# A change to a kernel

A Trainium2 kernel in raw Bass. Each change is traced through the code before it is run; then its result is given, and at the end why.

## The inputs

From the reference program:

~~~python
D_MODEL = 1024
BATCH = 1
SEQ = 256
DEPTH = 2
D_POOL = D_MODEL // 2
POOL_WINDOWS = (2, 4, 8, 16)
N_POOL_GROUPS = len(POOL_WINDOWS)
POOL_GROUP = D_POOL // N_POOL_GROUPS
D_ATTN = D_MODEL // 2
HEAD_DIM = 64
N_HEADS = D_ATTN // HEAD_DIM
DILATED_PATTERNS = ((128, 1), (512, 4), (2048, 16))
Q_BLOCK = 128
D_IN = D_POOL + 3 * D_ATTN
D_FF = 2816
N_EXPERTS = 8
TOP_K = 2
D_FF_EXPERT = 3584
EPS = 1e-6
N_DENSE = (DEPTH + 1) // 2
N_MOE = DEPTH // 2
D_MIX = D_MODEL
N_HEADS_A = 4
N_HEADS_B = 4
N_HEADS_C = D_MIX // HEAD_DIM - N_HEADS_A - N_HEADS_B
ROPE_DIM = HEAD_DIM // 4
ROPE_THETA = 500000.0
MOBA_BLOCK = 256
MOBA_TOPK = 3
DSA_TOPK = 256
IDX_HEADS = 8
IDX_DIM = 64
N_MOD = 9
RMS_EPS = 1e-6
NEG = -1e30
D_IN_2 = sum(SPLIT_SIZES)
_drawn_inputs = setup_inputs
def setup_inputs(seed=0):
    out = dict(first_inputs(seed))
    for name, value in second_inputs(seed + 1).items():
        if name != "x":
            out[name + "_2"] = value
    return out
def setup_inputs(seed=0):
    import zlib
    import numpy as np
    out = dict(_drawn_inputs(seed))
    spreads = {}
    factors = {'b_ada_2': 2.671, 'norm_g_2': 2.771, 'qk_g_2': 8.0, 'out_g_2': 4.263}
    for name, (base, spread) in spreads.items():
        noise = np.random.default_rng([zlib.crc32(name.encode()), seed]).standard_normal(out[name].shape)
        drawn = base * np.exp(spread * noise) if base else spread * noise
        out[name] = __import__('jax').numpy.asarray(drawn.astype(out[name].dtype))
    for name, factor in factors.items():
        out[name] = (out[name] * factor).astype(out[name].dtype)
    return out
~~~

## The kernel

This version passes the check below. Parts that the changes do not touch are left out, as marked.

~~~python
from contextlib import ExitStack
import concourse.bass as bass
import numpy as np
from concourse import mybir
P = 128
T = 256
D = 1024
KB = D // P
TT = T // P
D_FF = 2816
D_FFX = 3584
NE = 8
# ... lines 13 to 24 left out
CAP = 112
# ... lines 26 to 34 left out
F_ORDER = (8, 9, 10, 11, 12, 0, 1, 2, 3, 4, 5, 6, 7, 13, 17, 14, 18, 15, 19, 16, 20)
# ... lines 36 to 39 left out
FX = D_FFX // P
# ... lines 41 to 51 left out
HEAD_AT = {n: i for i, n in enumerate(HEADS)}
SECOND_AT = {n: i for i, n in enumerate(n for n in HEADS if HEADS[n] in FFN_STAGE)}
# ... lines 54 to 56 left out
FINAL_BANK = 3
# ... lines 58 to 63 left out
for _n, _w in (("ident", P), ("headmean", P), ("rot", P), ("after", P),
               ("cmask0", P), ("cmask1", T),
               ("lmult0", P), ("lmult1", T), ("strict", T + P), ("barred", T + P), ("cos", T), ("sin", T),
               ("invcnt", 4 * 16), ("iota", NE), ("slots", CAP)):
# ... lines 68 to 78 left out
def build(nc, x_in, wstream, astream, crow, wpool, wrouter, vectors, consts, out):
# ... lines 80 to 85 left out
    with ctx:
        def sb(name, shape, dtype=fp32):
            return ctx.enter_context(nc.sbuf_tensor(name, shape, dtype))
        def sem(name):
            return ctx.enter_context(nc.semaphore(name))
# ... lines 91 to 93 left out
        xT = sb("xT", [P, KB, T])
        hT = sb("hT", [P, KB, T])
        cat = hT
        a_parts = sb("a_parts", [P, 2, KB, T], fp32r)
        a_hi, a_lo = a_parts[:, 0], a_parts[:, 1]
        sq = sb("sq", [P, KB, T])
        proj = sb("proj", [P, 21, T])
# ... lines 101 to 105 left out
        spare = proj[:, 0:6, :].rearrange("p k t -> p (k t)")
        st_l = [proj[:, 8:13, :].rearrange("p k t -> p (k t)")[:, j * (T + P):(j + 1) * (T + P)] for j in range(3)]
        st_l += [spare[:, 0:T + P]]
        sm2 = (sm, sq[:, 4:8, :])
# ... lines 110 to 112 left out
        o_sq = sq[:, 0:2, :], proj[:, 6:8, :]
        relu_l = branch[:, 4 * T:12 * T].rearrange("p (b t) -> p b t", b=8)
        select = (sb("select0", [P, P]), sq[:, 3, :])
# ... lines 116 to 119 left out
        norm_s = pT[:, 0:2, :, :].rearrange("p a k t -> p a (k t)")
        sg, hid = sm[:, 0:2, :], sm[:, 2:4, :]
        hid_hi = sb("hid_hi", [P, 2, T], fp32r)
        hid_lo = sb("hid_lo", [P, 2, T], fp32r)
        ytok = proj[:, 0:2 * NE, :].rearrange("p (t j k) c -> p t j (k c)", t=TT, j=2)
        diag, gate = proj[:, 2 * NE, :], proj[:, 2 * NE + 1, :]
        place, gplace = (sq[:, i, :].rearrange("p (t c) -> p t c", t=TT) for i in range(2))
        scatter = sq[:, 2, :]
        logit_row = sq[0:NE, 3, :]
        rows = sq[:, 4:8, :].rearrange("p k t -> p (k t)")
        zeros = branch[:, 0:D]
        ada_w = proj[:, 0:ADA_SLOTS * D // T, :].rearrange("p k t -> p (k t)").rearrange(
            "p (s n) -> p s n", s=ADA_SLOTS)
        silu_row = vtok[:, 0, 0:D]
        htok = vtok[:, :, 0:D]
        up_hi, up_lo = w_hi[:, :, 0:2 * D], w_lo[:, :, 0:2 * D]
        he_hi, he_lo = (w[:, :, 2 * D:3 * D].rearrange("p b (k c) -> p b k c", k=KB) for w in (w_hi, w_lo))
        ye = pT[:, :, :, :].rearrange("p a t c -> p (a t c)")
# ... lines 138 to 141 left out
        slot_rows = nc.dram_tensor("slot_rows", (NE * CAP, D), fp32).ap()
        slot_out = nc.dram_tensor("slot_out", (NE * CAP, D), fp32).ap()
# ... lines 144 to 149 left out
        ones = sb("ones", [P, P])
        cst = sb("cst", [P, N_CONST])
        vec = sb("vec", [P, N_VEC])
        wp = proj[:, 16:20, :].rearrange("p (g h) (i f) -> p (g h i) f", g=4, i=2)
# ... lines 154 to 160 left out
        ps = ctx.enter_context(nc.psum_tensor("ps", [P, 8, 512], fp32))
        Y = ps[:, 0:4, :].rearrange("p b (h t) -> p (b h) t", h=2)
        SS = ps[:, 6, :]
# ... lines 164 to 180 left out
        const_set = sem("const_set")
        x_ready = sem("x_ready")
        sq_ready = sem("sq_ready")
        ss_ready = sem("ss_ready")
# ... lines 185 to 190 stand in the diff
        second_lo = sem("second_lo")
        pair_ready = sem("pair_ready")
        head_hi = sem("head_hi")
        head_lo = sem("head_lo")
# ... lines 195 to 238 left out
        ye_out = sem("ye_out")
# ... lines 240 to 260 left out
        xdown_done = sem("xdown_done")
        ye_ready = sem("ye_ready")
        ys_ready = sem("ys_ready")
        ys_added = sem("ys_added")
# ... lines 265 to 312 left out
        PIECES = CAP // PIECE
        ALL_IN = 16 * PIECES
# ... lines 315 to 329 left out
        for tiles in IN_TILES:
            units = []
            for i, (kind, j) in enumerate(tiles):
# ... lines 333 to 346 left out
        def turned_p(u, i, kt):
            if u % 2 == 0:
                return pT[:, i, u % 4 // 2, :]
            return proj[:, i if u % 4 == 1 else (4, 5, 8, 9)[i], kt * P:(kt + 1) * P]
# ... lines 351 to 366 left out
            return (2, 4)[h] if h < 2 else (1, 0, 2)[(h - 2) % 3]
        def after_bank(h):
            return (5, 7)[h % 2]
        def weigh_bank(pair):
# ... lines 371 to 376 stand in the diff
            if HEADS[n] in FFN_STAGE:
                return slice(half * D, (half + 1) * D)
            cut = UP if n else TILE // 2
            return slice(half * cut, cut + half * (TILE - cut))
# ... lines 381 to 398 left out
        def _(sp):
# ... lines 400 to 414 left out
            sp.dma_start(xT[:, :, :], x_in).then_inc(x_loaded, 16)
# ... lines 416 to 431 left out
            for a, b in ((0, 6), (6, KB)):
                sp.wait_ge(x_ready, KB * 10 + b)
                sp.dma_start(out[:, a:b, :], xT[:, a:b, :]).then_inc(stored, 16)
            sp.wait_ge(stored, 32)
        @block.gpsimd
        def _(pool):
            nc.gpsimd.memset(ones[:, :], 1.0).then_inc(const_set, 1)
            nc.gpsimd.memset(win[0][:, :, 0:16], 0.0).then_inc(const_set, 1)
            nc.gpsimd.memset(win[1][:, :, 0:16], 0.0).then_inc(const_set, 1)
            nc.gpsimd.memset(upad[:, :, 0:16], 0.0).then_inc(const_set, 1)
            pool.wait_ge(const_set, 4)
# ... lines 443 to 449 stand in the diff
            def ada_first(g):
                at = g * ADA_PER
                for i in range(ADA_SLOTS):
                    if at:
# ... lines 454 to 462 left out
            def windows(m):
# ... lines 464 to 467 left out
                for i, step in enumerate((1, 2, 4, 8)):
                    dst = win[i % 2]
                    after(pool, "pool", nc.gpsimd.tensor_tensor(
                        dst[:, i:4, 16:16 + T], src[:, i:4, 16:16 + T],
                        src[:, i:4, 16 - step:16 - step + T], ALU.add))
                    after(pool, "pool", nc.gpsimd.tensor_scalar(
                        sq[:, i, 16:T], dst[:, i, 32:16 + T], 0.5 / step, None, ALU.mult))
                    after(pool, "pool", nc.gpsimd.tensor_tensor(
                        sq[:, i, 0:16], dst[:, i, 16:32], C("invcnt")[:, i * 16:(i + 1) * 16], ALU.mult))
                    src = dst
                nc.gpsimd.tensor_tensor(sq[:, 0:4, :], sq[:, 0:4, :], upad[:, :, 16:16 + T],
                                        ALU.subtract).then_inc(d_ready, 1)
            def ropes(m):
                n = len(PAIRS) * (m - 2)
                for i, (b, w) in enumerate(PAIRS):
                    pool.wait_ge(rot_ready, n + i + 1)
                    nc.gpsimd.tensor_tensor(proj[:, b:b + w, :], proj[:, b:b + w, :],
                                            C("cos").unsqueeze(1).broadcast_to([P, w, T]), ALU.mult)\
                        .then_inc(cos_ready, 1)
            def sticks(m):
                n = 8 * (m - 2)
                for h in range(8):
# ... lines 490 to 492 left out
                    nc.gpsimd.tensor_tensor(st_d[:, h % 4, 1, :], st_d[:, h % 4, 1, :],
                                            C("barred"), ALU.add).then_inc(barred_ready, 1)
            def zero_slots():
                nc.gpsimd.memset(zeros, 0.0).then_inc(zero_set, 1)
                pool.wait_ge(zero_set, 1)
                for e in range(1, NE):
                    pool.dma_start(slot_rows[e * CAP:(e + 1) * CAP, :], zeros[0:CAP, :]).then_inc(zero_rows, 16)
                pool.dma_start(slot_out[(NE - 1) * CAP:NE * CAP, :], zeros[0:CAP, :]).then_inc(zero_rows, 16)
            def zero_outputs():
                pool.wait_ge(zero_rows, 16 * NE)
                pool.dma_start(slot_out[0:(NE - 1) * CAP, :], slot_rows[CAP:NE * CAP, :]).then_inc(zero_outs, 16)
            def token_rows():
# ... lines 505 to 513 left out
                pool.wait_ge(ye_out, ALL_IN * (NE - 1))
# ... lines 515 to 530 left out
            windows(1)
            norm(3)
            token_rows()
            norm(5)
# ... lines 535 to 540 stand in the diff
            sticks(2)
            pool.wait_ge(as_ready, KB * (SPLIT_INPUTS.index("c2") + 1))
            row()
            ada_first(2)
# ... lines 545 to 554 left out
        def _(act):
# ... lines 556 to 558 left out
            def head(n, half, unused=True):
# ... lines 560 to 566 left out
                nc.scalar.activation(w_hi[:, q % 2, at], ring[:, STARTS[stage] % NS, at], ACT.Copy)\
# ... lines 568 to 571 left out
            def norm(n):
# ... lines 573 to 580 left out
                for k in range(KB):
                    if n:
                        act.wait_ge(x_ready, KB * (n - 1 - (n == 5)) + k + 1)
                    nc.scalar.activation(sq[:, k, :], xT[:, k, :], ACT.Square,
# ... lines 585 to 593 left out
                inverse_root(norm_s[:, 1, :], norm_s[:, 0, :], SS[:, 0:T],
# ... lines 595 to 600 left out
                if n in HEADS:
                    if n == 0:
                        head(n, 1)
                    act.sem_inc(hi_ready, 1 if HEADS[n] in FFN_STAGE else 2)
                if n < 3:
                    split_input(f"n{n}", hT, h_ready, KB * n)
                elif n >= 5:
                    for k in range(KB):
# ... lines 609 to 613 left out
                        nc.scalar.activation(a_hi[:, k, :], sq[:, k, :], ACT.Identity, bias=shift)\
                            .then_inc(ah_ready, 1)
                        if n == 5:
                            nc.scalar.activation(hT[:, k, :], xT[:, k, :], ACT.Square).then_inc(final_sq, 1)
# ... lines 618 to 623 left out
            def second(n, half):
# ... lines 625 to 628 left out
                return nc.scalar.activation(w_hi[:, q, at], ring[:, r, at], ACT.Copy)
            def split_input(name, src, ready, before):
                for k in range(KB):
                    act.wait_ge(ready, before + k + 1)
                    nc.scalar.activation(a_hi[:, k, :], src[:, k, :], ACT.Copy).then_inc(ah_ready, 1)
# ... lines 634 to 652 left out
            def in_copies(m, first=0, end=None):
                stage = IN_STAGE[m]
                for n, (i, kind, at, last) in list(enumerate(UNITS[m // 2]))[first:end]:
                    bank = unit_bank(m, n)
# ... lines 657 to 662 left out
                    else:
# ... lines 664 to 669 left out
                        nc.scalar.activation(dst, ps[:, bank, 0:T], ACT.Copy, scale=scale).then_inc(in_copied, 1)
# ... lines 671 to 707 left out
            def copy_turned(u):
# ... lines 709 to 721 left out
                nc.scalar.activation(dst, src, ACT.Copy).then_inc(pt_copied, 1)
# ... lines 723 to 726 left out
            def pooled(m):
                for j in range(2):
                    act.wait_ge(z_ready, 2 * m + j + 1)
                    nc.scalar.activation(cat[:, 2 * j:2 * j + 2, :],
                                         ps[:, 6 + j, :].rearrange("p (b t) -> p b t", b=2),
                                         ACT.Copy).then_inc(z_copied, 1)
                act.wait_ge(z_copied, 2 * (m + 1))
                nc.scalar.activation(sq[:, 0:4, :], cat[:, 0:4, :], ACT.Square).then_inc(csq_ready, 1)
            def first_root(m):
                act.wait_ge(css_ready, 2 * m + 1)
                inverse_root(proj[:, 14, :], proj[:, 14, :], SS[:, 0:T], V("eps"), 1.0 / 512).then_inc(cat_root, 1)
            def second_root(m):
                act.wait_ge(css_ready, 2 * m + 2)
                inverse_root(proj[:, 15, :], proj[:, 15, :], ps[:, 7, 0:T], V("eps"), 1.0 / 512).then_inc(cat_root, 1)
# ... lines 741 to 745 left out
            def cat_hi(m, part):
                for k in part:
                    act.wait_ge(cat_ready, KB * m + k + 1)
                    nc.scalar.activation(a_hi[:, k, :], cat[:, k, :], ACT.Copy).then_inc(ah_ready, 1)
# ... lines 750 to 803 left out
            def copy_sticks(m, pair):
                act.wait_ge(co_ready, 8 * (m - 2) + 2 * pair + 2)
                o = ps[:, weigh_bank(pair), 0:T]
                nc.scalar.activation(sq[:, 4 + pair, :], o, ACT.Square).then_inc(co_squares, 1)
                nc.scalar.activation(cat[:, 4 + pair, :], o, ACT.Copy).then_inc(co_copied, 1)
# ... lines 809 to 874 left out
            def ffn(f, n):
                base, stage = chunks_before(f), FFN_STAGE[f]
                q0, i0 = SPLITS[stage], STARTS[stage]
                def chunk(c, r=0, last=False):
# ... lines 879 to 897 left out
                    nc.scalar.activation(sm[:, c % 2::2, :], gu[:, :, T:2 * T], ACT.Copy).then_inc(gu_copied, 1)
                    if f == 2 and c == 0:
                        act.wait_ge(final_ss, 1)
                        inverse_root(norm_s[:, 0, :], norm_s[:, 0, :], ps[:, FINAL_BANK, 0:T], V("eps"), 1.0 / D)\
# ... lines 902 to 913 left out
            def up_hi_half(n, r, half):
                s, n_in = moe_tile(n)
                act.wait_ge(tile_in[s], r * (16 * FX // NS) + n_in)
                nc.scalar.activation(up_hi[:, n % 2, half * D:(half + 1) * D], ring[:, s, half * D:(half + 1) * D],
                                     ACT.Copy).then_inc(xup_hi, 1)
            def down_hi(n, r):
                s, n_in = moe_tile(n)
                act.wait_ge(down_in[s], r * (16 * FX // NS) + n_in)
                nc.scalar.activation(wd_hi[:, n % 2, :], ring[:, s, UP:TILE], ACT.Copy).then_inc(xdown_hi, 1)
# ... lines 923 to 927 left out
            def moe_wide():
                for _ in range(PIECES * (NE - 1)):
                    act.sem_inc(ye_out, 16)
# ... lines 931 to 937 left out
            def tokens(n_e, r, half, bank):
                act.wait_ge(xg_ready, r * 2 + (2 * n_e + half + 1))
                nc.scalar.activation(he_hi[:, n_e % 2, 4 * half:4 * half + 4, 0:CAP],
                                     ps[:, bank, 0:4 * CAP].rearrange("p (k c) -> p k c", k=4), ACT.Copy)\
                    .then_inc(xg_hi, 1)
            def moe_fast():
                def expert(n_e, r, last=False):
                    for c in range(FX):
# ... lines 946 to 948 left out
                        nc.scalar.activation(sg[0:CAP, n % 2, 0:P], ps[0:CAP, 4 + n % 2, 0:P], ACT.Silu)\
# ... lines 950 to 952 left out
                        if not (last and c == FX - 1):
                            act.wait_ge(xdown_done, r * FX + (n + 2))
                            down_hi(n + 1, r)
                        act.wait_ge(xturn_ready, r * FX + (n + 3))
                        nc.scalar.activation(hid_hi[:, n % 2, 0:CAP], ps[:, 6, 0:CAP], ACT.Copy)\
# ... lines 958 to 960 left out
                        if n_e and c < 2:
                            act.wait_ge(xdown_done, r * FX + (n_e * FX + 2))
                            if n_e > 1 and c == 0:
                                act.wait_ge(ye_out, ALL_IN * (n_e - 1))
                            nc.scalar.activation(ye[0:CAP, c * 512:(c + 1) * 512],
                                                 ps[0:CAP, 2 * ((n_e - 1) % 2) + c, :], ACT.Copy).then_inc(ye_ready, 1)
                        if n_e and 2 <= c < 2 + PIECES:
                            if c == 2:
                                act.wait_ge(ye_ready, 2 * n_e)
                                act.wait_ge(zero_outs, 16)
                            a = PIECE * (c - 2)
                            act.dma_start(slot_out[(n_e - 1) * CAP + a:(n_e - 1) * CAP + a + PIECE, :],
                                          ye[a:a + PIECE, :]).then_inc(ye_out, 16)
                        if not last and 10 <= c < 10 + PIECES:
# ... lines 975 to 979 left out
                            act.dma_start(rows[a:a + PIECE, :],
                                          slot_rows[(n_e + 1) * CAP + a:(n_e + 1) * CAP + a + PIECE, :])\
# ... lines 982 to 985 left out
                        if n_e == 0 and c == TURN + 1:
                            act.wait_ge(gp_ready, 1)
                            nc.scalar.activation(scatter[0:CAP, :], ps[0:CAP, 7, 0:T], ACT.Copy).then_inc(gp_copied, 1)
                expert(0, 0)
                for n_e in range(1, NE - 1):
                    expert(n_e, 0)
# ... lines 992 to 1000 stand in the diff
                act.wait_ge(wide_ready, 1)
                is_wide = nc.scalar.value_load(wide[0:1, 0:1], min_val=0, max_val=1)
                with nc.scalar.If(is_wide == 0):
                    moe_fast()
# ... lines 1005 to 1014 left out
            for i in range(4):
                act.wait_ge(ht_ready, i + 1)
                nc.scalar.activation(htok[:, i // 2, (i % 2) * 512:(i % 2 + 1) * 512], ps[:, 4 + i % 2, :],
                                     ACT.Copy).then_inc(ht_copied, 1)
# ... lines 1019 to 1030 left out
        def _(dve):
# ... lines 1032 to 1039 left out
            def norm(n):
# ... lines 1041 to 1059 left out
                def scaled(k):
                    if n < 4:
                        g = V("norm_ffn" if n % 2 else "norm_mix", (n // 2) * KB + k)
                        nc.vector.scalar_tensor_tensor(hT[:, k, :], xT[:, k, :], g, norm_s[:, 1, :],
                                                       ALU.mult, ALU.mult).then_inc(h_ready, 1)
                    else:
                        by = both[:, 2 * KB + k:2 * KB + k + 1] if n == 5 else gs[:, n - 5, k:k + 1]
                        nc.vector.scalar_tensor_tensor(sq[:, k, :], xT[:, k, :], by, norm_s[:, 1, :],
                                                       ALU.mult, ALU.mult).then_inc(normed, 1)
                def rest(k):
                    dve.wait_ge(ah_ready, KB * e + k + 1)
                    if n >= 5:
                        dve.wait_ge(normed, KB * (n - 5) + k + 1)
                        at = s_at(k)
                        nc.vector.scalar_tensor_tensor(
                            a_lo[:, k, :], sq[:, k, :], mod[:, (n - 5) // 3, at:at + 1], a_hi[:, k, :],
                            ALU.add, ALU.subtract).then_inc(as_ready, 1)
                    else:
                        dve.wait_ge(h_ready, KB * n + k + 1)
                        nc.vector.tensor_tensor(a_lo[:, k, :], hT[:, k, :], a_hi[:, k, :],
# ... lines 1080 to 1091 left out
                if n in HEADS:
                    stage = HEADS[n]
                    dve.wait_ge(head_lo, 2 * HEAD_AT[n] + 2)
                    if stage in FFN_STAGE:
                        dve.sem_inc(split_ready, 1)
                        lo(stage, 1, D, UP, 2 * SPLITS[stage] + 1, False)
                    else:
                        dve.sem_inc(split_ready, 2)
                        dve.sem_inc(tile_used, 1)
                        lo_tiles(stage, [1])
            def lo(stage, i, a, b, n, free):
# ... lines 1103 to 1106 left out
                if free:
                    dve.wait_ge(split_ready, n + 1)
                    dve.sem_inc(tile_used, 1)
# ... lines 1110 to 1113 left out
            def residual(r, gate=None, early=None):
                for k in range(KB):
# ... lines 1116 to 1126 left out
                    ins.then_inc(x_ready, 1)
            def masked(u, mask):
                nk, buf, at = P * (u % 2 + 1), sm2[u % 2], 16 * (u % 2)
                bank = 0 if u < 8 else 4
# ... lines 1131 to 1202 left out
            def mixer2(m):
                l = m - 2
                tiles = STREAM[IN_STAGE[m]]
                def qk_scaled(blocks):
                    for b in blocks:
                        dve.wait_ge(root_ready, 2 * l + b // 4 + 1)
                        nc.vector.scalar_tensor_tensor(proj[:, b, :], proj[:, b, :],
                                                       qkg[:, 4 * l + b // 2:4 * l + b // 2 + 1],
                                                       hT[:, b, :], ALU.mult, ALU.mult).then_inc(qk_ready, 1)
# ... lines 1212 to 1224 left out
                def indexed(i):
# ... lines 1226 to 1233 left out
                    nc.vector.scalar_tensor_tensor(select[tt][:, 0:nk], relu_l[:, i % 8, 0:nk],
                                                   vtok[:, tt, i % 8:i % 8 + 1], so_far,
                                                   ALU.mult, ALU.add).then_inc(ir_used, 1)
# ... lines 1237 to 1257 left out
                def exponent(h):
# ... lines 1259 to 1261 left out
                    nc.vector.tensor_tensor(st_d[:, g % 4, 1, :], st_d[:, g % 4, 1, :],
                                            ps[:, after_bank(h), 0:T + P], ALU.add).then_inc(arg_ready, 1)
# ... lines 1264 to 1336 left out
            def ffn(f, n):
# ... lines 1338 to 1344 left out
                def chunk(c, r=0, last=False, blocks=()):
# ... lines 1346 to 1362 left out
                    dve.sem_inc(tile_used, 1)
# ... lines 1364 to 1404 left out
            def final_scaled(i):
                if i == 1:
                    dve.wait_ge(final_root, 1)
                if 1 <= i <= KB // 2:
                    for k in (2 * i - 2, 2 * i - 1):
                        nc.vector.scalar_tensor_tensor(xT[:, k, :], xT[:, k, :], V("final", k), norm_s[:, 0, :],
                                                       ALU.mult, ALU.mult).then_inc(x_ready, 1)
# ... lines 1412 to 1423 left out
            def moe_wide():
                slots()
                gates()
                dve.sem_inc(hid_wide, 2)
                dve.sem_inc(y_added, 1)
                with nc.vector.Fori(0, NE) as e:
# ... lines 1430 to 1435 left out
                    with nc.vector.Fori(0, FX // NS) as r:
                        for j in range(NS):
# ... lines 1438 to 1443 left out
                            dve.sem_inc(up_used, 1)
# ... lines 1445 to 1449 left out
                    for b in range(4):
                        x2 = xT[:, 2 * b:2 * b + 2, :]
                        if b == 0:
                            dve.wait_ge(y_added, e * 4 + 1)
                        nc.vector.tensor_tensor(x2, x2, ps[:, b, :].rearrange("p (h t) -> p h t", h=2),
                                                ALU.add).then_inc(y_added, 1)
                dve.wait_ge(y_added, 4 * NE + 1)
                dve.sem_inc(x_ready, KB)
            def tokens(n_e, r, half, bank):
                dve.wait_ge(xg_hi, r * 2 + (2 * n_e + half + 1))
                at = slice(4 * half, 4 * half + 4)
                nc.vector.tensor_tensor(he_lo[:, n_e % 2, at, 0:CAP],
                                        ps[:, bank, 0:4 * CAP].rearrange("p (k c) -> p k c", k=4),
                                        he_hi[:, n_e % 2, at, 0:CAP], ALU.subtract).then_inc(xg_lo, 1)
            def moe_fast():
                dve.wait_ge(xdown_first, 1)
                dve.wait_ge(xup_first, 2)
                dve.sem_inc(up_used, 2)
                dve.sem_inc(tile_used, 1)
                def spot(e, tt):
                    nc.vector.tensor_scalar(gplace[:, tt, 0:CAP], C("slots"), rt[:, 1, tt, e:e + 1],
                                            rt[:, 3, tt, e:e + 1], ALU.is_equal, ALU.mult).then_inc(gplace_ready, 1)
                def mix(tt, j):
# ... lines 1473 to 1476 left out
                    else:
                        dve.wait_ge(scaled_row, tt + 1)
                        nc.vector.scalar_tensor_tensor(ytok[:, tt, 0, :], ytok[:, tt, 1, :], rt[:, 10, tt, 0:1],
                                                       ytok[:, tt, 0, :], ALU.mult, ALU.add).then_inc(mixed_ready, 1)
                def add(i, half, bank):
                    dve.wait_ge(ys_ready, 2 * i + half + 1)
                    x4 = xT[:, 4 * half:4 * half + 4, :]
                    dve.wait_ge(ys_added, 2 * i + half + 1)
                    nc.vector.tensor_tensor(x4, x4, ps[:, bank:bank + 2, :].rearrange("p b (h t) -> p (b h) t", h=2),
                                            ALU.add).then_inc(ys_added, 1)
                def expert(n_e, r, last=False):
                    for c in range(FX):
# ... lines 1489 to 1491 left out
                        nc.vector.tensor_tensor(hid[0:CAP, n % 2, 0:P], sg[0:CAP, n % 2, 0:P], ps[0:CAP, 4 + n % 2, P:2 * P],
# ... lines 1493 to 1498 left out
                        nc.vector.tensor_tensor(hid_lo[:, n % 2, 0:CAP], ps[:, 6, 0:CAP], hid_hi[:, n % 2, 0:CAP],
# ... lines 1500 to 1502 left out
                        for half in range(2):
                            if last and c == TURN_BACK[half] + 1:
                                add(0, half, 2 * ((n_e - 1) % 2))
# ... lines 1506 to 1513 left out
                        if last and MIX <= c < MIX + 2 * TT:
                            mix(*divmod(c - MIX, 2))
                expert(0, 0)
# ... lines 1517 to 1527 stand in the diff
                dve.sem_inc(ys_added, 1)
                tokens(0, 0, 0, 6)
                up_lo_half(1, 0, 1)
# ... lines 1531 to 1539 left out
            def router():
# ... lines 1541 to 1551 left out
                def first_max(mx, onehot):
# ... lines 1553 to 1555 left out
                    tt_(t0, t0, iota, ALU.add)
# ... lines 1557 to 1562 left out
                tt_(lg, lg, t1, ALU.add)
                first_max(m2, oh2)
                nc.vector.tensor_tensor(lg, oh1, oh2, ALU.add).then_inc(mask_ready, 1)
# ... lines 1566 to 1571 left out
                for tt in range(TT):
                    nc.vector.tensor_scalar(place[:, tt, 0:CAP], C("slots"), rt[:, 1, tt, 0:1],
# ... lines 1574 to 1576 left out
                nc.vector.tensor_scalar(wide[:, :], m1[:, 0, :], CAP + 0.5, None, ALU.is_gt)\
# ... lines 1578 to 1582 left out
            def slots():
                t0, t1, oh1, oh2, own = (rt[:, i, :, :] for i in (1, 2, 3, 4, 6))
                iota = C("iota").unsqueeze(1).broadcast_to([P, TT, NE])
                after(dve, "dve", nc.vector.tensor_scalar(t1, t0, CAP - 1.0, None, ALU.min))
                after(dve, "dve", nc.vector.scalar_tensor_tensor(t1, iota, float(CAP), t1, ALU.mult, ALU.add))
                for j, onehot in enumerate((oh1, oh2)):
                    tt_(own, onehot, t1, ALU.mult)
                    after(dve, "dve", nc.vector.tensor_reduce(rt[:, 5, :, 1 + j:2 + j], own, AX, ALU.add))
                    nc.vector.tensor_scalar(slot_of[:, j, :].unsqueeze(2), rt[:, 5, :, 1 + j:2 + j], 0.0, None, ALU.add)\
                        .then_inc(slots_ready, 1)
            def gates():
# ... lines 1594 to 1599 left out
                after(dve, "dve", nc.vector.tensor_scalar(idx, e2, 1.0, None, ALU.add))
# ... lines 1601 to 1604 left out
                tt_(oh1, oh1, oh2, ALU.add)
            def modulation(g):
                cols = slice(g * ADA_PER, (g + 1) * ADA_PER)
                dve.wait_ge(ada_used, (g + 1) * ADA_PER)
                after(dve, "dve", nc.vector.tensor_tensor(mod_all[:, cols], mod_all[:, cols],
                                                          V("b_ada", g * ADA_PER, ADA_PER), ALU.add))
                for n in ((0,), (1, 2), (3,), (4, 5))[g]:
                    l, j = divmod(n, 3)
                    scale = mod[:, l, (3 * j + 1) * KB:(3 * j + 2) * KB]
                    nc.vector.scalar_tensor_tensor(gs[:, n, :], scale, 1.0, V("norm_g", n * KB, KB),
                                                   ALU.add, ALU.mult).then_inc(mod_step, 1)
# ... lines 1616 to 1623 left out
                dve.sem_inc(mod_done, 1)
# ... lines 1625 to 1637 left out
            for l in range(2):
                norm(5 + 3 * l)
                ffn(2 + 2 * l, FF)
                if l == 0:
                    dve.wait_ge(x_ready, KB * 5)
# ... lines 1643 to 1650 left out
        def _(pe):
            mm = nc.tensor.matmul
            pe.wait_ge(const_set, 4)
            for _ in range(WARM):
                mm(ps[:, 7, 0:P], ones[:, :], ones[:, :], start=True, stop=True)
            pe.wait_ge(x_loaded, 16 * 2)
            def mm3(o, stationary, moving, start, stop):
                mm(o, stationary[0], moving[0], start=start, stop=False, skip_group_check=True)
                mm(o, stationary[0], moving[1], start=False, stop=False, skip_group_check=True)
                return mm(o, stationary[1], moving[0], start=False, stop=stop, skip_group_check=True)
            def parts(stage, i, a, b):
                q = (SPLITS[stage] + i) % 2
                return w_hi[:, q, a:b], w_lo[:, q, a:b]
            def wait_half(stage, i, k):
                if k % (KB // 2) == 0:
                    pe.wait_ge(split_ready, 2 * (SPLITS[stage] + i) + k // (KB // 2) + 1)
# ... lines 1667 to 1686 stand in the diff
                if half is not None:
                    pe.wait_ge(head_lo, 2 * HEAD_AT[n] + half + 1)
                wait_input(f"n{n}", k)
            def wait_h(n, k):
                pe.wait_ge(h_ready, KB * n + k + 1)
            def inproj(m, n):
# ... lines 1693 to 1704 left out
                for n, (i, kind, at, last) in enumerate(UNITS[m // 2]):
                    if i:
                        bank = unit_bank(m, n)
                        pe.wait_ge(in_copied, bank_free(m, n))
                        b = (at - FB * (at // FB)) if kind == "f" else at[1]
                        for k in range(KB):
                            if b == 0:
                                wait_half(stage, i, k)
                            if kind == "f":
                                a = k * COLS + b * P
                                ins = mm3(ps[:, bank, 0:T], parts(stage, i, a, a + P),
                                          (a_hi[:, k, :], a_lo[:, k, :]), k == 0, k == KB - 1)
                            else:
# ... lines 1718 to 1720 left out
                                ins = mm3(ps[:, bank, 0:cols], (a_hi[:, k, tokens], a_lo[:, k, tokens]),
# ... lines 1722 to 1727 left out
            def between_units1(m, n):
# ... lines 1729 to 1740 left out
                if n == 12:
                    pe.wait_ge(d_ready, m + 1)
                    for g in range(4):
                        ins = mm(ps[:, 6 + g // 2, (g % 2) * T:(g % 2 + 1) * T], wp[:, 4 * m + g, :],
                                 sq[:, g, :], start=True, stop=True)
# ... lines 1746 to 1756 left out
            def between_units(m, n):
                l, u, before = m - 2, 4 * m, UNITS_BEFORE[m]
                if n == 15:
                    pe.wait_ge(qsq_ready, l + 1)
                    pe.wait_ge(ir_ready, 16 * (l + 1))
                    for b in range(KB):
                        ins = mm(ps[:, 4 + b // 2, (b % 2) * T:(b % 2 + 1) * T], C("headmean"), hT[:, b, :],
# ... lines 1764 to 1779 left out
                for i in INDEX_JOBS.get(n, ()):
# ... lines 1781 to 1787 left out
                    mm(ps[:, index_bank(i), 0:P * (tt + 1)], proj[r:r + HD, 8 + j // 2, tt * P:(tt + 1) * P],
                       proj[r:r + HD, 12, 0:P * (tt + 1)], start=True, stop=True).then_inc(il_ready, 1)
# ... lines 1790 to 1814 left out
            def outproj1(m):
                stage, u = IN_STAGE[m] + 1, 4 * m
                def blocks(i, p):
# ... lines 1818 to 1870 left out
            def scores(u, tt, qb, kb):
                nk, bank = P * (tt + 1), 0 if u < 8 else 4
# ... lines 1873 to 1888 left out
            def values(u, tt, v0):
# ... lines 1890 to 1894 left out
                bank = 4 + u % 2 if u < 8 else 3
# ... lines 1896 to 1948 left out
            def tails(m, h):
# ... lines 1950 to 1961 left out
                mm(a[:, T:T + P], C("after"), spm[:, T:T + P], start=True, stop=True).then_inc(af_ready, 1)
# ... lines 1963 to 2008 left out
            def ffn(f, n, norm_n):
                base, stage = chunks_before(f), FFN_STAGE[f]
                q0 = SPLITS[stage]
                def up(c, r=0):
# ... lines 2013 to 2016 left out
                    for k, g in [(k, g) for k in range(KB) for g in range(2)] if c < 2 else \
# ... lines 2018 to 2026 left out
                        bank = gu_bank(c) + g
# ... lines 2028 to 2058 left out
            def router():
# ... lines 2060 to 2085 left out
                mm(ps[:, 7, 2 * NE:3 * NE], ones[:, :], m1, start=False, stop=True).then_inc(pos_ready, 1)
                fill(0, 2)
                pe.wait_ge(ht_copied, 4)
            def moe_wide():
                t0 = STARTS[MOE_STAGE]
                def up(j, c, n_in):
# ... lines 2092 to 2095 left out
                    for g in range(2):
                        for k in range(KB):
                            ins = mm(ps[:, 4 + b, g * T:(g + 1) * T], w[:, k, g, :], hT[:, k, :],
                                     start=k == 0, stop=k == KB - 1)
                    ins.then_inc(gu_wide, 1)
                def down(j, c, n_in, first=False):
# ... lines 2102 to 2105 left out
                    for d in range(KB):
                        ins = mm(Y[:, d, :], w[:, d, :], hid[:, b, :], start=first and d % 2 == 0,
                                 stop=False, skip_group_check=True)
                    ins.then_inc(tile_used, 1)
                with nc.tensor.Fori(0, NE) as e:
                    pe.wait_ge(diag_wide, e + 1)
                    for tt in range(TT):
                        ins = mm(ps[:, 6, tt * P:(tt + 1) * P], ones[:, :], diag[:, tt * P:(tt + 1) * P],
# ... lines 2114 to 2129 left out
            def gather(half, bank):
                for k in range(4 * half, 4 * half + 4):
                    for tt in range(TT):
                        ins = mm(ps[:, bank, (k % 4) * CAP:(k % 4 + 1) * CAP], htok[:, tt, k * P:(k + 1) * P],
                                 place[:, tt, 0:CAP], start=tt == 0, stop=tt == TT - 1)
                ins.then_inc(xg_ready, 1)
            def moe_fast():
                def turn(n, r):
                    pe.wait_ge(xmul_ready, r * FX + (n + 3))
                    pe.wait_ge(xhid_lo, r * FX + (n + 2))
                    nc.tensor.transpose(ps[:, 6, 0:CAP], hid[0:CAP, n % 2, 0:P], C("ident")[0:CAP, 0:CAP]).then_inc(xturn_ready, 1)
                def up(n, r, first=False):
                    b, n_e = n % 2, n // FX
                    pe.wait_ge(xmul_ready, r * FX + (n + 1))
                    for k in range(KB):
# ... lines 2145 to 2156 left out
                        ins = mm3(ps[0:CAP, 4 + b, 0:T], (he_hi[:, n_e % 2, k, 0:CAP], he_lo[:, n_e % 2, k, 0:CAP]),
                                  (up_hi[:, b, at], up_lo[:, b, at]), k == 0, k == KB - 1)
                    ins.then_inc(xup_done, 1)
                def down(n, r):
                    b, c, bank = n % 2, n % FX, 2 * (n // FX % 2)
                    pe.wait_ge(xhid_lo, r * FX + (n + 3))
                    pe.wait_ge(tile_used, r * FX + (STARTS[MOE_STAGE] + n + 1))
                    for i, (h, w) in enumerate(((hid_hi, wd_hi), (hid_hi, wd_lo), (hid_lo, wd_hi))):
                        for half in range(2):
                            ins = mm(ps[0:CAP, bank + half, :], h[:, b, 0:CAP], w[:, b, half * D // 2:(half + 1) * D // 2],
                                     start=c == 0 and i == 0, stop=c == FX - 1 and i == 2, skip_group_check=True)
                    ins.then_inc(xdown_done, 1)
                def turn_rows(n_e, half):
                    for k in range(4 * half, 4 * half + 4):
                        ins = nc.tensor.transpose(ps[:, 7, (k % 4) * CAP:(k % 4 + 1) * CAP],
                                                  rows[0:CAP, k * P:(k + 1) * P], C("ident")[0:CAP, 0:CAP])
                    ins.then_inc(xg_ready, 1)
                def turn_back(half, bank):
                    for d in range(4 * half, 4 * half + 4):
                        for tt in range(TT):
                            at = (d % 2) * T + tt * P
# ... lines 2178 to 2188 stand in the diff
                        if last and c == FX - 1:
                            turn(n, r)
                        else:
                            up(n + 1, r)
                        if n_e > 1 and c == 0:
                            pe.wait_ge(ye_ready, 2 * (n_e - 1))
                        down(n, r)
                        for half in range(2):
                            if last and c == TURN_BACK[half]:
                                pe.wait_ge(mixed_ready, TT)
                                pe.wait_ge(ye_ready, 2 * n_e)
                                if half:
                                    pe.wait_ge(ys_added, 2)
                                turn_back(half, 2 * ((n_e - 1) % 2))
                            if not last and c == GATHER[half]:
                                if half:
                                    pe.wait_ge(xg_lo, r * 2 + (2 * n_e + 3))
                                else:
                                    pe.wait_ge(rows_in, ALL_IN * (n_e + 1))
# ... lines 2208 to 2210 left out
                        if n_e == 0 and c == TURN:
                            pe.wait_ge(gplace_ready, TT)
                            pe.wait_ge(xg_lo, 2)
                            for tt in range(TT):
                                ins = nc.tensor.transpose(ps[0:CAP, 7, tt * P:(tt + 1) * P],
                                                          gplace[:, tt, 0:CAP], C("ident"))
                            ins.then_inc(gp_ready, 1)
                pe.sem_inc(xdown_done, 2)
                pe.sem_inc(xturn_ready, 2)
                up(0, 0, first=True)
                expert(0, 0)
                for n_e in range(1, NE - 1):
                    expert(n_e, 0)
# ... lines 2224 to 2231 stand in the diff
                pe.wait_ge(wide_ready, 1)
                gather(1, 7)
                is_wide = nc.tensor.value_load(wide[0:1, 0:1], min_val=0, max_val=1)
                with nc.tensor.If(is_wide == 0):
# ... lines 2236 to 2269 left out
def _constants():
# ... lines 2271 to 2298 left out
    cos, sin = np.ones((P, T), np.float32), np.zeros((P, T), np.float32)
# ... lines 2300 to 2307 left out
    put("slots", np.broadcast_to(np.arange(CAP), (P, CAP)))
    return c
def kernel(**inputs):
# ... lines 2311 to 2315 left out
    def add(tiles):
        nonlocal at
        stream[at:at + len(tiles)] = tiles
        at += len(tiles)
    for l in range(2):
        u, q, k, v = np.split(a["w_in"][l], 4, axis=1)
        add(_proj_tiles(np.concatenate([q[:, :256], k[:, :256], u, q[:, 256:], k[:, 256:]], axis=1)))
# ... lines 2323 to 2329 left out
    for l in range(2):
# ... lines 2331 to 2333 left out
        blocks = np.split(np.concatenate([qa, ka, qb, kb, qi, ki, ki, qc, kc], axis=1), len(F_ORDER), axis=1)
        blocks = [blocks[b] for b in F_ORDER]
# ... lines 2336 to 2368 left out
~~~

## The check

Each version is built for the chip and then run in the instruction-level simulator with its race detector on. The run must end, and the outputs must be finite and agree with the reference within bounds. A version can fail by a data race, a semaphore race, a deadlock, NaN or inf, wrong values, a read of memory that it has not written, or a refusal by the build. The simulator fills memory that was never written with NaN and refuses most reads of bytes that still belong to an earlier tile.

## Change 1, to the kernel above

~~~diff
--- before.py
+++ after.py
@@ -185,6 +185,7 @@
         both_squares = sem("both_squares")
         both_roots = sem("both_roots")
         final_sq = sem("final_sq")
+        final_pairs = sem("final_pairs")
         final_ss = sem("final_ss")
         final_root = sem("final_root")
         second_hi = sem("second_hi")
@@ -371,6 +372,8 @@
             return (4, 3)[pair % 2]
         def o_root_of(j):
             return o_sq[j] if j < 2 else sq[:, j + 2:j + 3, :]
+        def last_bank(j):
+            return 2 * ((NE - 1 + j // 2) % 2) + j % 2
         def index_bank(i):
             return 4 + i % 4
         def head_part(n, half):
@@ -443,7 +446,9 @@
             def row():
                 pool.dma_start(silu_row, crow).then_inc(crow_in, 16)
             def norm(n):
-                for i in range(3):
+                if n == 5:
+                    pool.sem_inc(pair_ready, 3)
+                for i in range(0 if n == 5 else 3):
                     pool.wait_ge(sq_ready, KB * norm_at(n) + 2 * i + 2)
                     nc.gpsimd.tensor_tensor(sq[:, 2 * i, :], sq[:, 2 * i, :], sq[:, 2 * i + 1, :], ALU.add)\
                         .then_inc(pair_ready, 1)
@@ -535,6 +540,10 @@
             pool.wait_ge(x_ready, KB * 4)
             row()
             ada_first(1)
+            for i in range(KB // 2):
+                pool.wait_ge(final_sq, 2 * i + 2)
+                nc.gpsimd.tensor_tensor(hT[:, 2 * i, :], hT[:, 2 * i, :], hT[:, 2 * i + 1, :], ALU.add)\
+                    .then_inc(final_pairs, 1)
             ada_rest(1)
             norm(6)
             ropes(2)
@@ -992,9 +1001,7 @@
                 expert(NE - 1, 0, last=True)
                 act.wait_ge(xdown_done, NE * FX + 2)
                 act.wait_ge(ye_out, ALL_IN * (NE - 1))
-                for c in range(2):
-                    nc.scalar.activation(ye[0:CAP, c * 512:(c + 1) * 512], ps[0:CAP, 2 * ((NE - 1) % 2) + c, :], ACT.Copy)\
-                        .then_inc(ye_ready, 1)
+                nc.scalar.activation(ye[0:CAP, 0:512], ps[0:CAP, 2 * ((NE - 1) % 2), :], ACT.Copy).then_inc(ye_ready, 1)
             def moe():
                 tokens(0, 0, 0, 6)
                 tokens(0, 0, 1, 7)
@@ -1517,11 +1524,15 @@
                 for n_e in range(1, NE - 1):
                     expert(n_e, 0)
                 expert(NE - 1, 0, last=True)
-                for half in range(2):
-                    add(1, half, 2 * ((NE - 1 + half) % 2))
-                for half in range(2):
-                    dve.wait_ge(ys_added, 4 + half)
-                    dve.sem_inc(x_ready, KB // 2)
+                dve.wait_ge(xdown_done, NE * FX + 2)
+                dve.wait_ge(ye_out, ALL_IN * (NE - 1))
+                nc.vector.tensor_copy(ye[0:CAP, 512:1024], ps[0:CAP, 2 * ((NE - 1) % 2) + 1, :]).then_inc(ye_ready, 1)
+                dve.wait_ge(ys_added, 3)
+                for j in range(KB // 2):
+                    dve.wait_ge(ys_ready, j + 3)
+                    x2 = xT[:, 2 * j:2 * j + 2, :]
+                    nc.vector.tensor_tensor(x2, x2, ps[:, last_bank(j), :].rearrange("p (h t) -> p h t", h=2), ALU.add)\
+                        .then_inc(x_ready, 2)
             def moe():
                 dve.sem_inc(xmul_ready, 2)
                 dve.sem_inc(xhid_lo, 2)
@@ -1667,20 +1678,21 @@
             def wait_input(name, k):
                 pe.wait_ge(as_ready, KB * SPLIT_INPUTS.index(name) + k + 1)
             def norm(n):
-                for i, k in enumerate((0, 2, 6, 4, 7)):
-                    if k < 6:
+                blocks = range(KB) if n == 5 else (0, 2, 6, 4, 7)
+                for k in blocks:
+                    if k < 6 and n != 5:
                         pe.wait_ge(pair_ready, 3 * norm_at(n) + k // 2 + 1)
                     else:
                         pe.wait_ge(sq_ready, KB * norm_at(n) + k + 1)
-                    ins = mm(SS[:, 0:T], ones[:, :], sq[:, k, :], start=i == 0, stop=i == 4)
+                    ins = mm(SS[:, 0:T], ones[:, :], sq[:, k, :], start=k == 0, stop=k == KB - 1)
                 ins.then_inc(ss_ready, 1)
                 if n in HEADS:
                     for _ in range(6):
                         mm(ps[:, 7, 0:T], ones[:, :], xT[:, 0, :] if n == 0 else C("cos"), start=True, stop=True)
             def final_sum():
-                for k in range(KB):
-                    pe.wait_ge(final_sq, k + 1)
-                    ins = mm(ps[:, FINAL_BANK, 0:T], ones[:, :], hT[:, k, :], start=k == 0, stop=k == KB - 1)
+                for i in range(KB // 2):
+                    pe.wait_ge(final_pairs, i + 1)
+                    ins = mm(ps[:, FINAL_BANK, 0:T], ones[:, :], hT[:, 2 * i, :], start=i == 0, stop=i == KB // 2 - 1)
                 ins.then_inc(final_ss, 1)
             def wait_head(n, k):
                 half = head_half(n, k)
@@ -2178,11 +2190,12 @@
                             ins = nc.tensor.transpose(ps[:, bank + d % 4 // 2, at:at + P],
                                                       ytok[:, tt, 0, d * P:(d + 1) * P], C("ident"))
                     ins.then_inc(ys_ready, 1)
-                def scatter_half(half, bank):
-                    for d in range(4 * half, 4 * half + 4):
-                        ins = mm(ps[:, bank + d % 4 // 2, (d % 2) * T:(d % 2 + 1) * T], ye[0:CAP, d * P:(d + 1) * P],
+                def scatter_last():
+                    for d in range(KB):
+                        ins = mm(ps[:, last_bank(d // 2), (d % 2) * T:(d % 2 + 1) * T], ye[0:CAP, d * P:(d + 1) * P],
                                  scatter[0:CAP, :], start=d % 2 == 0, stop=True, skip_group_check=True)
-                    ins.then_inc(ys_ready, 1)
+                        if d % 2:
+                            ins.then_inc(ys_ready, 1)
                 def expert(n_e, r, last=False):
                     for c in range(FX):
                         n = n_e * FX + c
@@ -2224,8 +2237,7 @@
                 expert(NE - 1, 0, last=True)
                 pe.wait_ge(ye_ready, 2 * NE)
                 pe.wait_ge(ys_added, 3)
-                for half in range(2):
-                    scatter_half(half, 2 * ((NE - 1 + half) % 2))
+                scatter_last()
             def moe():
                 pe.wait_ge(place_ready, TT)
                 gather(0, 6)
~~~

### Trace

1. The diff in order.
- New semaphore `final_pairs`.
- New `last_bank(j)` maps j = 0..3 to PSUM banks.
- Pool `norm(5)`: three pair sums become `sem_inc(pair_ready, 3)`.
- Pool, after `ada_first(1)`: four in-place adds on `hT`, which wait on `final_sq` and increment `final_pairs`.
- ACT, end of `moe_fast`: one `ye` copy (bank 2) instead of two.
- DVE, end of `moe_fast`: the other `ye` copy (bank 3), then four adds into `xT`, each giving `x_ready` +2. `add(1, ...)` and the waits on `ys_added` 4 and 5 go.
- PE `norm`: eight blocks of `sq` for n = 5. `final_sum`: four matmuls on even `hT` blocks.
- PE `scatter_last`: eight matmuls, `ys_ready` after each pair.

2. Banks. NE - 1 = 7. `last_bank(0)` = 2·(7%2)+0 = 2, `last_bank(1)` = 3, `last_bank(2)` = 2·(8%2)+0 = 0, `last_bank(3)` = 1. The old calls used base 2 for half 0 and base 0 for half 1, so the banks are the same. Each `start` is on d even, the first write of its bank, and the odd d takes the other 256 columns with cleared bits. The flags give an overwrite in both halves.

3. The split `ye` copy. ACT reads bank 2 and writes columns 0..511; DVE reads bank 3 and writes columns 512..1023. Is this a bank collision? The banks differ, so no. Both queues wait `xdown_done` ≥ NE*FX + 2, so the last `down` has landed, and `ye_out` ≥ ALL_IN*(NE-1), so the outgoing DMAs have read `ye`. An fp32 `tensor_copy` from PSUM to SBUF is legal on VectorE.

4. `ye_ready` now has two incrementers. Earlier increments total 14: expert loop n_e = 1..7, two each. In the last expert PE waits 2*n_e = 14 before `turn_back`, well before its last `down` feeds `xdown_done`. Increments 15 and 16 therefore follow every wait for 14. PE waits 2 * NE = 16, which needs both. No ambiguity.

5. `ys_added`. The initial `sem_inc` gives 1; `add(0,0)` gives 2 and `add(0,1)` gives 3. PE waits 3 before `scatter_last`, so banks 0 and 1 have been read before they are overwritten. DVE waits 3 before its `xT` adds, so its own earlier `xT` writes are complete. `ys_ready` is 2 after both `turn_back` calls, then 3, 4, 5, 6. DVE waits j + 3 = 3, 4, 5, 6: each bank's pair of matmuls has finished before the read.

6. `x_ready` counts. ACT `norm(5)` waits KB*(5-1-1) + k + 1 = 25 + k. Before this tail the value is 24; the adds raise it to 26, 28, 30, 32. k = 0, 1 pass at 26, k = 2, 3 at 28, and so on. Each `xT` block is ready when it is squared, and the total is still 8, equal to the wide path's `sem_inc(x_ready, KB)`.

7. What else does the early `x_ready` release? ACT's loop writes `sq[:, k, :]`. The names living in `sq` at that time are `place, gplace` (blocks 0, 1), `scatter = sq[:, 2, :]`, `logit_row` (block 3) and `rows` (blocks 4 to 7). `scatter` is the moving operand of all eight matmuls in `scatter_last`: `scatter[0:CAP, :]`, d = 0..7.
- Trip j = 0: d = 0, 1 finish, `ys_ready` = 3, DVE adds, `x_ready` = 26. ACT squares into `sq` 0 and 1, which PE no longer reads here.
- Trip j = 1: d = 2, 3 finish, `ys_ready` = 4, DVE adds bank 3, `x_ready` = 28. ACT's k = 2 wait is 27 and passes. It writes all 128 partitions of `sq[:, 2, :]`.
- At that point PE owes d = 4, 5, 6, 7, all reading `sq[0:112, 2, :]`. Their completion is signalled only by `ys_ready` 5 and 6, which DVE waits on for j = 2 and 3, after the increment to 28.

8. Could something still order ACT's k = 2 write behind d = 7? In the old code, `add(1, 1, ...)` waited `ys_ready` ≥ 4, the end of all the scatter matmuls, on the DVE queue before either `sem_inc(x_ready, KB // 2)`. That wait protected `scatter` and is removed. ACT's own tail waits only `xdown_done`, `ye_out` and then `x_ready`. PE's stream order holds back PE alone. The lines before the ACT loop (573-580) and between `moe` and `norm(5)` are left out; none printed waits on `ys_ready` in ACT.

9. Is the overlap real in time? The Trainium skill's architecture page says that engines run in parallel and are ordered only by semaphores. After d = 3, PE has four more 256-column fp32 matmuls, while DVE needs one 512-element add and ACT its third square. The windows are near enough to overlap, and no printed edge orders them.

10. `pair_ready`. The Trainium skill notes that a sequencer increment may fire before an earlier engine instruction completes. Here `token_rows` with its wait on `ye_out` lies between `norm(3)`'s adds and the `sem_inc`. PE no longer waits on `pair_ready` for n = 5, so the +3 only keeps later counts aligned.

11. PE `norm`: for n = 5, k = 0..7 each wait their own `sq_ready`, with start at 0 and stop at 7. For other n the order 0, 2, 6, 4, 7 has k = 0 first and k = 7 last, so the flags are unchanged. The scaled writes into `sq` follow the root and so follow the sum.

12. `final_pairs`: waits 2, 4, 6, 8 on `final_sq` cover both blocks; the adds are SBUF only, legal on GpSimd. PE waits i + 1 before reading block 2i. Pool completions are in issue order on disjoint blocks per add. Whether `ada_first(1)` depends on something behind `final_ss` cannot be settled, as lines 454-462 are left out; nothing printed closes such a cycle.

13. Weighing. Sums, banks and counts hold. The fault met first is the unordered ACT write of `sq[:, 2, :]` in `norm(5)` against PE's reads of `scatter` for d = 4..7. It lies on the fast path, ahead of the `final_pairs` work. The race detector is expected to report it; only an unseen ACT wait could close it.

Verdict before the run: it fails with a data race (chance of passing: 13 in 100).

### Result

The version failed with a data race.

~~~text
RaceCondition: Single-core race (core 0)
WRITE(sq) without proper synchronization with prior op READ(sq) which is PE instruction #9680, but this WRITE is only synchronized with PE instructions through #9676.
Prior Instruction I-25743 :  PE Matmult out=[dt.float32@ps_set+768:[[4096, 128], [1, 256]]] in=[dt.float32@sq_set+512:[[2048, 112], [1, 256]], dt.float32@pT_set+896:[[1024, 112], [1, 128]]] start_tensor_calc=False stop_tensor_calc=True tile_size=(128, 128) tile_position=(0, 0)  update:S[ys_ready]++1
Current Instruction I-5745 : ACT Activation wait:S[x_ready]>=27 out=[dt.float32@sq_set+512:[[2048, 128], [1, 256]]] in=[dt.float32@xT_set+512:[[2048, 128], [1, 256]], 0, dt.float32@both_set+10:[[25, 128], [1, 1]], 0] func=ActivationFunctionType.Square  update:S[sq_ready]++1
~~~

## Trying a fix

Steps 7 and 8 found this fault. The READ is PE #9680, d = 7 of `scatter_last`, at `sq_set+512`, the start of `scatter`. The WRITE is ACT's k = 2 square behind `x_ready` >= 27, ordered only through #9676, d = 3. ACT needs a wait for `ys_ready` 6.

~~~diff
--- before.py
+++ after.py
@@ -1003,4 +1003,5 @@
                 act.wait_ge(ye_out, ALL_IN * (NE - 1))
                 nc.scalar.activation(ye[0:CAP, 0:512], ps[0:CAP, 2 * ((NE - 1) % 2), :], ACT.Copy).then_inc(ye_ready, 1)
+                act.wait_ge(ys_ready, KB // 2 + 2)
             def moe():
                 tokens(0, 0, 0, 6)
~~~

`ys_ready` reaches 2 + 4 = 6 only after d = 7, so every later ACT write of `sq` follows all reads of `scatter`. The wait stands after ACT's `ye` copy, which PE needs, and PE's other needs come from DVE, so no cycle closes. It lies inside `moe_fast`, so the wide path is untouched. The per-bank adds and `x_ready` steps stay. The remaining risk is a hidden fault in the `final_pairs` work, whose surroundings are partly left out. Chance of passing: 84 in 100.

The patched version passed the check.

The run confirms that ordering ACT behind d = 7 removes the race, and no second fault showed; the patched version was not run on a chip. The patch cures the fault with more order than needed: only the k = 2 square had to wait, and with it those behind it in ACT's queue, yet k = 0 and k = 1 now wait too, so their overlap with the last scatter matmuls is given up. A wait for `ys_ready` 6 in DVE before its j = 1 add would leave them free, but would hold the adds j = 1 to 3 behind d = 7; it was not run.

## Why change 1 failed

A buffer that another engine reads may be overwritten only once every such read is done, so the writer must be ordered behind a signal that comes no earlier than the last read. `scatter` is one block of `sq` that all eight matmuls of `scatter_last` read, so a signal after one bank's pair frees that bank for its add but not the block. Before the change, `add(1, 1, ...)` waited for the last scatter matmul's `ys_ready` before any `sem_inc(x_ready, KB // 2)`.

A chip is exposed too. By the Trainium skill's architecture page engines run in parallel and synchronize only through semaphores, so a late matmul can take squares for scatter weights. The failed version was not run on a chip, so no wrong value was seen.

The trace in hindsight. The forecast was right, and for the real cause. Steps 7 and 8 decided it, and they hold.

Step 8 left ACT's unprinted lines open; the result settles that no order on d = 7 stands there. Step 9's overlap in time was an estimate that the detector did not need. Step 12 left `ada_first(1)` open; the patched version keeps the same `final_pairs` code and passed, so no cycle arises there.

To carry over. When one counting signal after a whole phase is split into a signal per piece, list every buffer that the waiters may then overwrite, aliases included, and check that no later piece still reads it, as each `scatter_last` matmul reads the one `scatter` block.
